# A change to a kernel

A Trainium2 kernel in raw Bass. Each change is traced through the code before it is run; then its result is given, and at the end why.

## The inputs

From the reference program:

~~~python
D_MODEL = 1024
BATCH = 1
SEQ = 256
DEPTH = 2
CHUNK = 64
Q_BLOCK = 128
MLA_HEADS = 8
MLA_Q_LORA = 384
MLA_KV_LORA = 256
MLA_NOPE_DIM = 64
MLA_ROPE_DIM = 32
MLA_V_DIM = 64
ROPE_THETA = 10000.0
SWA_Q_HEADS = 8
SWA_KV_HEADS = 2
SWA_HEAD_DIM = 64
SWA_WINDOW = 128
SWA_WINDOW_CHUNKS = SWA_WINDOW // CHUNK
DENSE_FF = 2816
N_EXPERTS = 8
TOP_K = 2
EXPERT_FF = 3584
N_DENSE = (DEPTH + 1) // 2
N_MOE = DEPTH // 2
N_BRANCHES = 2
RMS_EPS = 1e-6
NEG_INF = -1e30
IN_SIZES = (
    MLA_Q_LORA,
    MLA_KV_LORA,
    MLA_ROPE_DIM,
    SWA_Q_HEADS * SWA_HEAD_DIM,
    SWA_KV_HEADS * SWA_HEAD_DIM,
    SWA_KV_HEADS * SWA_HEAD_DIM,
    N_BRANCHES * D_MODEL,
)
IN_COLS = sum(IN_SIZES)
IN_OFFSETS = [int(v) for v in np.cumsum(IN_SIZES)[:-1]]
kernel_name = "hybrid_mla_swa_sink_moe_streaming"
_drawn_inputs = setup_inputs
def setup_inputs(seed: int = 0) -> dict:
    key = jax.random.key(seed)
    ks = jax.random.split(key, 32)
    f32 = jnp.float32
    def nrm(k, shape, fan_in):
        return jax.random.normal(k, shape, f32) * (fan_in ** -0.5)
    def gain(k, shape):
        return 1.0 + 0.1 * jax.random.normal(k, shape, f32)
    return {
        "x": jax.random.normal(ks[0], (BATCH, SEQ, D_MODEL), f32),
        "g_attn_norm": gain(ks[1], (DEPTH, D_MODEL)),
        "w_in": nrm(ks[2], (DEPTH, D_MODEL, IN_COLS), D_MODEL),
        "b_gate": 0.1 * jax.random.normal(ks[3], (DEPTH, N_BRANCHES * D_MODEL), f32),
        "g_q_norm": gain(ks[4], (DEPTH, MLA_Q_LORA)),
        "w_q_up": nrm(ks[5], (DEPTH, MLA_Q_LORA, MLA_HEADS * (MLA_NOPE_DIM + MLA_ROPE_DIM)), MLA_Q_LORA),
        "g_kv_norm": gain(ks[6], (DEPTH, MLA_KV_LORA)),
        "w_kv_up": nrm(ks[7], (DEPTH, MLA_KV_LORA, MLA_HEADS * (MLA_NOPE_DIM + MLA_V_DIM)), MLA_KV_LORA),
        "sinks": jax.random.normal(ks[8], (DEPTH, SWA_Q_HEADS), f32),
        "w_br_mla": nrm(ks[9], (DEPTH, MLA_HEADS * MLA_V_DIM, D_MODEL), MLA_HEADS * MLA_V_DIM),
        "w_br_swa": nrm(ks[10], (DEPTH, SWA_Q_HEADS * SWA_HEAD_DIM, D_MODEL), SWA_Q_HEADS * SWA_HEAD_DIM),
        "w_out": nrm(ks[11], (DEPTH, D_MODEL, D_MODEL), D_MODEL),
        "g_ffn_norm": gain(ks[12], (DEPTH, D_MODEL)),
        "dense_w_gate": nrm(ks[13], (N_DENSE, D_MODEL, DENSE_FF), D_MODEL),
        "dense_w_up": nrm(ks[14], (N_DENSE, D_MODEL, DENSE_FF), D_MODEL),
        "dense_w_down": nrm(ks[15], (N_DENSE, DENSE_FF, D_MODEL), DENSE_FF),
        "w_router": nrm(ks[16], (N_MOE, D_MODEL, N_EXPERTS), D_MODEL),
        "moe_w_gate": nrm(ks[17], (N_MOE, N_EXPERTS, D_MODEL, EXPERT_FF), D_MODEL),
        "moe_w_up": nrm(ks[18], (N_MOE, N_EXPERTS, D_MODEL, EXPERT_FF), D_MODEL),
        "moe_w_down": nrm(ks[19], (N_MOE, N_EXPERTS, EXPERT_FF, D_MODEL), EXPERT_FF),
        "g_final": gain(ks[20], (D_MODEL,)),
    }
def setup_inputs(seed=0):
    import zlib
    import numpy as np
    out = dict(_drawn_inputs(seed))
    spreads = {}
    factors = {'g_q_norm': 3.485, 'sinks': 2.873}
    for name, (base, spread) in spreads.items():
        noise = np.random.default_rng([zlib.crc32(name.encode()), seed]).standard_normal(out[name].shape)
        drawn = base * np.exp(spread * noise) if base else spread * noise
        out[name] = __import__('jax').numpy.asarray(drawn.astype(out[name].dtype))
    for name, factor in factors.items():
        out[name] = (out[name] * factor).astype(out[name].dtype)
    return out
~~~

## The kernel

This version passes the check below. Parts that the changes do not touch are left out, as marked.

~~~python
from contextlib import ExitStack
import concourse.bass as bass
from concourse import mybir
F32 = mybir.dt.float32
F32R = mybir.dt.float32r
I32 = mybir.dt.int32
ALU = mybir.AluOpType
ACT = mybir.ActivationFunctionType
AX = mybir.AxisListType.X
P = 128
D = 1024
SEQ = 256
NB = SEQ // P
KD = D // P
# ... lines 15 to 40 left out
S, SE = 3, 4
N = 512
# ... lines 43 to 62 left out
G_LAYER = KD + KQ + KKV + KD
G_ATTN, G_Q, G_KV, G_FFN = 0, KD, KD + KQ, KD + KQ + KKV
# ... lines 65 to 77 left out
def trunk(nc, x, w_in, b_gate, w_q_up, w_kv_up, sinks, w_br_mla, w_br_swa, w_out, dense_w_gate, dense_w_up,
# ... lines 79 to 82 left out
    def rows(w, k0, kt, c0, n):
        units.append((w[k0 * P:(k0 + kt) * P, c0:c0 + n].rearrange("(k p) n -> p k n", p=P), kt, n))
# ... lines 85 to 124 left out
    with ExitStack() as ctx:
        used = [(nc.sbuf_base + 31) // 32 * 32]
        def place(name, shape, dt, offset=None):
# ... lines 128 to 130 left out
            if offset is None:
# ... lines 132 to 135 left out
        def sem(name):
            return ctx.enter_context(nc.semaphore(name))
# ... lines 138 to 147 left out
        hTh = place("hTh", [P, KD, SEQ], F32R)
        hTl = place("hTl", [P, KD, SEQ], F32R)
# ... lines 150 to 167 left out
        heTh = place("heTh", [P, KD, P], F32R, o_g)
        heTl = place("heTl", [P, KD, P], F32R, o_g + 4096)
# ... lines 170 to 174 left out
        xT = place("xT", [P, KD + KD * SEQ], F32, o_g)
# ... lines 176 to 204 left out
        wr = place("wr", [P, KD, NE], F32)
        wrg = place("wrg", [P, KD * NE + P - NE], F32)
# ... lines 207 to 227 left out
        A = [ctx.enter_context(nc.psum_tensor(f"A{i}", [P, N], F32)) for i in range(4)]
# ... lines 229 to 232 left out
        before = cst[:, K_BEFORE:K_BEFORE + P]
# ... lines 234 to 258 left out
        norm_T, norm_hi, norm_lo = sem("norm_T"), sem("norm_hi"), sem("norm_lo")
        def split_of(n, k):
            return KD * (NORM_AT[n] - 1) + k
# ... lines 262 to 287 left out
        he_hi, he_lo = sem("he_hi"), sem("he_lo")
# ... lines 289 to 297 left out
        def times(e, per):
            return 0 if e is None else e * per
# ... lines 300 to 309 left out
        def split_hi(act, u, e=None):
# ... lines 311 to 313 left out
            if g is not None and g >= SE:
# ... lines 315 to 320 left out
        def split_lo(dve, u, e=None):
            n = UNIT if u >= UM else units[u][1] * units[u][2]
            dve.wait_ge(hi_done, u + 1 + times(e, EU))
            hi, lo = split_slot(u, e)
            nc.vector.tensor_tensor(lo[:, :n], raw[:, u % R, :n], hi[:, :n].bitcast(F32), ALU.subtract
# ... lines 326 to 333 left out
        def split_tile(u, kk, n, c0=0, width=None, e=None):
            a = kk * n + c0
            b = a + (n if width is None else width)
            hi, lo = split_slot(u, e)
            return hi[:, a:b], lo[:, a:b]
        def product(o, hi, lo, wh, wl, start, stop):
            nc.tensor.matmul(o, hi, wh, start=start, stop=False)
            nc.tensor.matmul(o, hi, wl, start=False, stop=False)
            return nc.tensor.matmul(o, lo, wh, start=False, stop=stop)
# ... lines 343 to 348 left out
        BR = [[A[:2], A[2:]], [DN, T]]
        MB = A[:2] + T
        KV = [A[:2], DN]
        QB = T + A[:2] + T + DN
        QT_ORDER = [0, 1, 4, 5, 2, 3, 6, 7]
        OUT = [DN, A[2:]]
        COUNTS = [A[2]] + DN
        def turned_bank(j):
            return T[1] if j == EG else T[(j - 1) % 2]
        def turned(j, b):
            return T[b] if j < DG else A[2 + b]
        def down_order(j):
            if j < DG:
                return [(b, h, [DN, T][b][h]) for b in range(NB) for h in range(2)]
            return [(b, h, A[2 * b + h]) for h in range(2) for b in range(NB)]
        block = ctx.enter_context(nc.Block())
        @block.sync
        def _(sp):
# ... lines 367 to 369 left out
            def load_turned(i, k0, k1):
                c = slice(0 if k0 == 0 else KD + k0 * SEQ, KD + k1 * SEQ)
                sp.dma_start(xT[:, c], x_turned[:, c]).then_inc(turned_landed[i], 16)
            def load(u, dst_u, src, kt, n, e=None):
                if u >= R:
                    sp.wait_ge(lo_done, u - R + 1 + times(e, EU))
                sp.dma_start(raw[:, dst_u, :kt * n].rearrange("p (k n) -> p k n", k=kt), src
                             ).then_inc(raw_landed[dst_u], 16)
            for u, (src, kt, n) in enumerate(units):
                if u == 0:
                    load_turned(0, 0, 2)
                if u < HALVED:
# ... lines 382 to 385 left out
                    if u == 0:
                        load_turned(2, 4, KD)
                else:
                    load(u, u % R, src, kt, n)
# ... lines 390 to 397 left out
            def expert_loads(base, e):
# ... lines 399 to 401 left out
                def take(src, kt, n):
                    nonlocal i
                    load(base + i, (base + i) % R, src, kt, n, e)
# ... lines 405 to 425 left out
        def _(act):
# ... lines 427 to 441 left out
            def norm_high(n, gains, fills=range(4)):
                for i in fills:
                    act.wait_ge(norm_T, 4 * (NORM_AT[n] - 2) + i + 1)
                    for kk in range(2):
                        k = 2 * i + kk
                        nc.scalar.activation(hTh[:, k, :], TB[i][:, kk * SEQ:(kk + 1) * SEQ], ACT.Copy,
                                             scale=gcol[:, gains + k:gains + k + 1]).then_inc(norm_hi, 1)
            def turned_high(k0, k1):
                for k in range(k0, k1):
                    nc.scalar.activation(hTh[:, k, :], xT[:, KD + k * SEQ:KD + (k + 1) * SEQ], ACT.Copy,
                                         scale=xT[:, k:k + 1]).then_inc(norm_hi, 1)
# ... lines 453 to 461 left out
            for l in range(DEPTH):
# ... lines 463 to 465 left out
                else:
# ... lines 467 to 471 left out
                    turned_high(4, KD)
# ... lines 473 to 482 left out
                for g, (c0, n) in enumerate(PROJ):
# ... lines 484 to 487 left out
                    nc.scalar.activation(pj[:, 0, c0:c0 + n], A[2 * (g % 2)][:, :n], ACT.Copy,
# ... lines 489 to 520 left out
                for i in range(2):
# ... lines 522 to 524 left out
                    nc.scalar.activation(qn[:, 0, 4 * i:4 * i + 4, :], [A, DN][i][0][:, :4 * QK], ACT.Copy,
# ... lines 526 to 528 left out
                for n in range(2):
                    kv = A[n][:].rearrange("p (h c) -> p h c", h=4)
# ... lines 531 to 538 left out
                def exps(f):
# ... lines 540 to 544 left out
                    for i, h in enumerate(heads):
                        s = sx[:, f % 2, i * w:(i + 1) * w]
                        scores = s if kind else A[f % 2][:, i * w:(i + 1) * w]
# ... lines 548 to 587 left out
                for i in range(4):
                    lead.to(at[l, "out"] + (1 if i < 2 else 3))
                    act.wait_ge(mg_T[l], i + 1)
                    nc.scalar.activation(hTh[:, 2 * i:2 * i + 2, :], MB[i][:].rearrange("p (k t) -> p k t", k=2),
# ... lines 592 to 598 left out
                if l == 0:
                    u0 = at[0, "ffn"]
                    for j in range(DG + 1):
# ... lines 602 to 604 left out
                        if j < DG:
                            act.wait_ge(unit_used, u + 2)
                            for b in range(NB):
                                if j:
                                    act.wait_ge(ff_ready[0], NB * (j - 1) + b + 1)
                                nc.scalar.activation(sg[:, b, :n], A[b][:, :n], ACT.Silu, scale=st[:, 12 + b:13 + b]
# ... lines 611 to 655 left out
            def tokens_high(i, n, e, bank):
                act.wait_ge(gathered, 2 * n + i + 1 + e * 2)
                for kk in range(4):
                    k = 4 * i + kk
                    c = G_LAYER + G_FFN + k
                    nc.scalar.activation(heTh[:, k, :], bank[:, kk * P:(kk + 1) * P], ACT.Copy,
                                         scale=gcol[:, c:c + 1]).then_inc(he_hi, 1)
            def expert(base, n, e, following):
                ahead = Lead(act, split_hi, base, base + EU + (S if following else 0), e)
                ahead.next += S
                for j in range(EG + 1):
# ... lines 667 to 681 left out
                    if j < EG:
# ... lines 683 to 685 left out
                        nc.scalar.activation(sg[:, j % 2, :], A[j % 2][:], ACT.Silu).then_inc(silu_done[1], 1)
# ... lines 687 to 723 left out
            act.wait_ge(routed, 1)
            more = act.value_load(flag[0:1, 0:1], min_val=0, max_val=1)
            with act.If(more < 1):
                last_root()
            with act.Else():
                act.wait_ge(unit_used, UM + NE * EU)
                with act.Fori(0, NE) as e:
                    split_head(UM + NE * EU, e)
                    head(NE, e)
                    expert(UM + NE * EU, NE, e, False)
                act.wait_ge(x_added[1], X_AGAIN + 4 * NE)
                last_root()
        @block.vector
        def _(dve):
            own = [0]
            def done(ins):
                own[0] += 1
                ins.then_inc(dve_own, 1)
                return own[0]
            def settle():
                dve.wait_ge(dve_own, own[0])
            lead = Lead(dve, split_lo, HALVED, UM)
            def turned_low(k0, k1):
                for k in range(k0, k1):
                    dve.wait_ge(norm_hi, split_of(0, k + 1))
                    nc.vector.scalar_tensor_tensor(hTl[:, k, :], xT[:, KD + k * SEQ:KD + (k + 1) * SEQ], xT[:, k:k + 1],
                                                   hTh[:, k, :].bitcast(F32), ALU.mult, ALU.subtract
                                                   ).then_inc(norm_lo, 1)
            def first_low(u, half, ready, signal):
                dve.wait_ge(ready, u + 1)
                c = slice(half * 2 * N, (half + 1) * 2 * N)
                nc.vector.tensor_tensor(wlo[:, u, c], raw[:, u, c], whi[:, u, c].bitcast(F32), ALU.subtract
                                        ).then_inc(signal, 1)
            def invert(n):
                dve.wait_ge(norm_root, NORM_AT[n])
                nc.vector.reciprocal(st[:, 12:14], st[:, 2:4]).then_inc(norm_inv, 1)
# ... lines 760 to 768 stand in the diff
            nc.vector.memset(ones[:], 1.0).then_inc(ones_set, 1)
            nc.vector.memset(eps[:], EPS).then_inc(ones_set, 1)
            for l in range(DEPTH):
                if l:
                    norm_low(1, G_LAYER + G_ATTN)
                else:
                    for i in range(2):
                        turned_low(2 * i, 2 * i + 2)
                        first_low(0, i, (first_hi, hi_done)[i], (first_lo, lo_done)[i])
                    turned_low(4, KD)
                    for i in range(2):
                        first_low(1, i, (first_hi, hi_done)[i], (first_lo, lo_done)[i])
                lead.to(at[l, "in"] + (2 if l else 3))
                invert(l)
                for g, (c0, n) in enumerate(PROJ):
                    u = at[l, "in"] + 2 * g + 1
                    lead.to(u + 3)
                    dve.wait_ge(unit_used, u + 1)
                    nc.vector.tensor_scalar(pj[:, 1, c0:c0 + n], A[2 * (g % 2) + 1][:, :n], st[:, 13:14], None,
                                            ALU.mult).then_inc(proj_dve[l], 1)
                for i in range(3):
                    dve.wait_ge(lat_hi[l], min(2 * i + 2, KQ + KKV))
                    for kk in range(2 if i < 2 else 1):
                        k = 2 * i + kk
                        c = l * G_LAYER + G_Q + k
                        nc.vector.scalar_tensor_tensor(
                            latTl[:, k, :], TB[i][:, kk * SEQ:(kk + 1) * SEQ], gcol[:, c:c + 1],
                            latTh[:, k, :].bitcast(F32), ALU.mult, ALU.subtract).then_inc(lat_lo[l], 1)
                dve.wait_ge(proj_act[l], 3)
                dve.wait_ge(proj_dve[l], 3)
                def rope(x1, x2, cos, sin, t, o1, o2, outs):
                    done(nc.vector.tensor_tensor(t[0], x1, cos, ALU.mult))
                    done(nc.vector.tensor_tensor(t[1], x2, sin, ALU.mult))
                    done(nc.vector.tensor_tensor(t[2], x1, sin, ALU.mult))
                    done(nc.vector.tensor_tensor(t[3], x2, cos, ALU.mult))
                    settle()
# ... lines 805 to 818 left out
                def gate_add(g):
# ... lines 820 to 822 left out
                    for b in range(NB):
                        nc.vector.scalar_tensor_tensor(gates[:, g, b, :], A[2 + b][:], st[:, 12 + b:13 + b],
# ... lines 825 to 831 left out
                for i in range(2):
# ... lines 833 to 835 left out
                    nc.vector.tensor_scalar(qn[:, 1, 4 * i:4 * i + 4, :], [A, DN][i][1][:, :4 * QK].rearrange(
# ... lines 837 to 854 left out
                def mask_max(f):
# ... lines 856 to 859 left out
                    sc = A[f % 2][:].rearrange("p (h k) -> p h k", h=nh)
# ... lines 861 to 924 left out
                def merged_low(half):
                    for i in range(2 * half, 2 * half + 2):
                        lead.to(at[l, "out"] + (1 if i < 2 else 3))
                        dve.wait_ge(mg_hi[l], i + 1)
                        nc.vector.tensor_tensor(hTl[:, 2 * i:2 * i + 2, :],
                                                MB[i][:].rearrange("p (k t) -> p k t", k=2),
                                                hTh[:, 2 * i:2 * i + 2, :].bitcast(F32), ALU.subtract
                                                ).then_inc(mg_lo[l], 1)
                for kind in range(2):
                    for n in range(2):
                        if l == 1 and kind == n == 0:
                            dve.wait_ge(router_landed, 16)
                            c = G_LAYER + G_FFN
                            nc.vector.memset(wrg[:, KD * NE:], 0.0).then_inc(wr_gained, 1)
                            nc.vector.tensor_tensor(wrg[:, :KD * NE].rearrange("p (k e) -> p k e", k=KD), wr[:],
                                                    gcol[:, c:c + KD].unsqueeze(2).broadcast_to([P, KD, NE]),
# ... lines 941 to 969 left out
                if l == 0:
# ... lines 971 to 973 left out
                    for j in range(DG + 1):
# ... lines 975 to 985 left out
                        if j < DG:
                            lead.to(u + 6)
                            dve.wait_ge(unit_used, u + 4)
                            for b in range(NB):
# ... lines 990 to 992 left out
                                nc.vector.scalar_tensor_tensor(av[:, b, :n], A[2 + b][:, :n], st[:, 12 + b:13 + b],
# ... lines 994 to 997 left out
                        for g in {0: [], DG - 1: [], DG: [DG - 1, DG]}.get(j, [j]):
                            if g == DG:
                                lead.to(at[1, "in"] + 1)
                            for i, (b, h, bank) in enumerate(down_order(g)):
# ... lines 1002 to 1007 left out
                                nc.vector.tensor_tensor(c, bank[:], c, ALU.add).then_inc(x_added[0], 1)
# ... lines 1009 to 1013 left out
            def rank_block(b):
                dve.wait_ge(logits_done, b + 1)
                done(nc.vector.tensor_copy(lg[:, b], A[b][:, :NE]))
# ... lines 1017 to 1047 left out
            dve.wait_ge(counted, NB + 1)
            done(nc.vector.tensor_reduce(most[:], COUNTS[NB][:, :NE], AX, ALU.max))
            settle()
            nc.vector.sem_inc(lmax_ready, 1)
            nc.vector.tensor_scalar(flag[:], most[:], float(P), None, ALU.is_gt).then_inc(routed, 1)
            def combine():
                dve.wait_ge(lexp_done, NB)
                done(nc.vector.tensor_tensor(pe8[:], pe8[:], mask[:], ALU.mult))
                settle()
                done(nc.vector.tensor_reduce(psum8[:], pe8[:], AX, ALU.add))
                settle()
                done(nc.vector.reciprocal(psum8[:], psum8[:]))
                settle()
                nc.vector.tensor_tensor(comb[:], pe8[:], psum8[:].unsqueeze(2).broadcast_to([P, NB, NE]), ALU.mult
                                        ).then_inc(comb_ready, 1)
            def choose(turn, col, chosen_before):
                nc.vector.tensor_copy(posc[:], pos[:, :, bass.ds(col, 1)].rearrange("p b a -> p (b a)")
                                      ).then_inc(selected, 1)
                dve.wait_ge(selected, chosen_before + 1)
                for b in range(NB):
                    nc.vector.tensor_scalar(pick[:, b], cst[:, K_IOTA + turn * P:K_IOTA + (turn + 1) * P],
                                            posc[:, b:b + 1], None, ALU.is_equal).then_inc(picked, 1)
            def weigh(turn, col, chosen_before, placed=False):
                if not placed:
                    nc.vector.tensor_copy(posc[:], pos[:, :, bass.ds(col, 1)].rearrange("p b a -> p (b a)")
                                          ).then_inc(selected, 1)
                nc.vector.tensor_copy(combc[:], comb[:, :, bass.ds(col, 1)].rearrange("p b a -> p (b a)")
                                      ).then_inc(selected, 1)
                dve.wait_ge(selected, chosen_before + (1 if placed else 2))
                for b in range(NB):
                    nc.vector.tensor_scalar(cw[:, b], cst[:, K_IOTA + turn * P:K_IOTA + (turn + 1) * P],
                                            posc[:, b:b + 1], combc[:, b:b + 1], ALU.is_equal, ALU.mult
                                            ).then_inc(weighed, 1)
            def add_back(b, r):
                dve.wait_ge(back_landed, 16 * 2 * NB)
                dve.wait_ge(weights_known, 1)
                dve.wait_ge(x_added[1], 4 + 2 * b + r)
# ... lines 1085 to 1093 stand in the diff
                        heTh[:, k, :].bitcast(F32), ALU.mult, ALU.subtract).then_inc(he_lo, 1)
            def add_spread(b, banks, full, value, added):
                for h in range(2):
                    dve.wait_ge(full, value + h)
                    c = xs[:, b, h * N:(h + 1) * N]
                    nc.vector.tensor_tensor(c, banks[h][:], c, ALU.add).then_inc(added, 1)
            def expert(base, n, e, following):
                ahead = Lead(dve, split_lo, base, base + EU + (S if following else 0), e)
                ahead.next += S
                for j in range(EG + 1):
                    u = base + group_at(j)
                    ahead.to(u + (5 if j < EG else 2))
                    if j:
                        dve.wait_ge(ff_hi[1], EG * n + j + e * EG)
                        nc.vector.tensor_tensor(aTl[:, (j - 1) % 2], turned_bank(j)[:].rearrange("p (k t) -> p k t", k=4),
                                                aTh[:, (j - 1) % 2].bitcast(F32), ALU.subtract).then_inc(ff_lo[1], 1)
                    if n == 0 and e == 0 and j == 0:
                        combine()
                    if n == 0 and e == NE - 2 and j == EG - 2:
                        weigh(0, NE - 1, 0)
                    if j < EG:
                        ahead.to(u + (7 if j < EG - 1 else 6))
                        dve.wait_ge(unit_used, u + 4 + e * EU)
                        dve.wait_ge(silu_done[1], EG * n + j + 1 + e * EG)
                        nc.vector.tensor_tensor(av[:, j % 2], A[2 + j % 2][:], sg[:, j % 2], ALU.mult
                                                ).then_inc(ff_ready[1], 1)
                    if n == 0 and e == NE - 1 and 3 <= j < 3 + 2 * NB:
                        add_back((j - 3) // 2, (j - 3) % 2)
                    if following and j >= EG - 1:
                        ahead.to(u + (7 if j < EG else 3))
                        tokens_low(j - EG + 1, n + 1, e, T[0])
                ahead.to(base + EU + S)
                if n == 0 and e:
                    dve.wait_ge(rows_landed_out, 16 * e)
                dve.wait_ge(unit_used, base + EU + e * EU)
                nc.vector.tensor_copy(oe[:, N:], DN[1][:]).then_inc(oe_dve, 1)
            for i in range(2):
# ... lines 1131 to 1134 left out
            def last_adds():
                dve.wait_ge(x_added[1], X_AGAIN)
                for b in range(NB):
                    add_spread(b, A[2 * b:], last_full, 2 * b + 1, last_added)
            def last_rows():
                dve.wait_ge(gfin_landed, 16)
                for b in range(NB):
                    dve.wait_ge(norm_root, NORM_AT[4] + b)
                    nc.vector.reciprocal(st[:, 12 + b:13 + b], st[:, 8 + b:9 + b]).then_inc(norm_inv, 1)
                    dve.wait_ge(norm_inv, NORM_AT[4] + b)
                    nc.vector.scalar_tensor_tensor(gout[:, b, :], xs[:, b, :], st[:, 12 + b:13 + b], gfin[:],
                                                   ALU.mult, ALU.mult).then_inc(rows_ready, 1)
            more = dve.value_load(flag[0:1, 0:1], min_val=0, max_val=1)
            with dve.If(more < 1):
                last_adds()
                last_rows()
            with dve.Else():
                last_adds()
                with dve.Fori(0, NE) as e:
                    choose(1, e, 2 + e * 2)
                    weigh(1, e, 3 + e * 2, True)
                    Lead(dve, split_lo, UM + NE * EU, UM + NE * EU + S, e).to(UM + NE * EU + S)
                    for i in range(2):
                        tokens_low(i, NE, e, T[i])
                    expert(UM + NE * EU, NE, e, False)
                    for b in range(NB):
                        add_spread(b, DN, oe_full, 2 * b + 1 + e * 4, x_added[1])
                dve.wait_ge(x_added[1], X_AGAIN + 4 * NE)
                last_rows()
        @block.tensor
        def _(pe):
            def turn_x(n, x_there, halves):
                for i in range(4):
                    if i % 2 == 0:
                        pe.wait_ge(x_there, halves[i // 2])
                    for kk in range(2):
                        for b in range(NB):
                            k = 2 * i + kk
# ... lines 1173 to 1191 stand in the diff
            def first_unit(u, n):
                for half in range(2):
                    pe.wait_ge(norm_lo, split_of(0, 4 * u + 2 * half + 2))
                    if u + half == 0:
                        stir(5)
                    pe.wait_ge(lo_done if half else first_lo, u + 1)
                    for b in range(NB):
                        for kk in range(2):
                            k = 4 * u + 2 * half + kk
                            wh, wl = split_tile(u, 2 * half + kk, n)
                            last = product(A[b][:, :n], hTh[:, k, b * P:(b + 1) * P], hTl[:, k, b * P:(b + 1) * P],
                                           wh, wl, k == 0, k == KD - 1)
                last.then_inc(unit_used, 1)
            pe.wait_ge(ones_set, 1)
            stir(12)
            for l in range(DEPTH):
                if l:
                    turn_x(1, x_added[0], (X_DENSE - 2, X_DENSE))
                for g, (c0, n) in enumerate(PROJ):
                    u = at[l, "in"] + 2 * g
                    if g == 2:
                        pe.wait_ge(proj_act[l], 1)
                        pe.wait_ge(proj_dve[l], 1)
                    for h in range(2):
# ... lines 1216 to 1223 stand in the diff
                    pe.wait_ge(const_landed, 16)
                for i in range(3):
                    for kk in range(2 if i < 2 else 1):
                        k = 2 * i + kk
                        for b in range(NB):
                            last = nc.tensor.transpose(TB[i][:, (kk * NB + b) * P:(kk * NB + b + 1) * P],
                                                       pj[:, b, k * P:(k + 1) * P], ident)
                    last.then_inc(lat_T[l], 1)
                for h in range(2):
                    columns(at[l, "gate0"] + h, 4 * h, 4, KD, N, hTh, hTl, A[2:])
                pe.wait_ge(lat_lo[l], KQ + KKV)
                pe.wait_ge(proj_act[l], 3)
                pe.wait_ge(proj_dve[l], 3)
                pe.wait_ge(kdup_done[l], 2)
                for i in range(3):
                    for s in range(2):
                        for b in range(NB):
                            c = C_QS + (2 * i + s) * P
                            src = pj[:, b, c:c + P] if i < 2 else kdup[:, b, s].rearrange("p r d -> p (r d)")
                            last = nc.tensor.transpose([T[0], T[1], DN[1]][i][:, (s * NB + b) * P:(s * NB + b + 1) * P],
                                                       src, ident)
                    last.then_inc(win_T[l], 1)
                for i in range(2):
                    if i:
                        pe.wait_ge(win_act[l], 2)
                    columns(at[l, "q"] + i, 0, KQ, KQ, 4 * QK, latTh, latTl, [A, DN][i])
                def half_unit(i):
                    u, b = at[l, "gate"] + i // 2, i % 2
                    if u < at[l, "br"]:
                        if i % 4 == 0:
                            pe.wait_ge(gate_added[l], 2 + i // 2)
                        block_of(u, b, 4 * (u - at[l, "gate"]) % KD, 4, KD, N, hTh, hTl, A[2 + b])
                    else:
                        if b == 0:
                            pe.wait_ge(masked[l], NF - MLA_FILLS)
                            pe.wait_ge(o_lo[l], 2)
                        block_of(u, b, 0, 4, 4, N, oTh[:, 0], oTl[:, 0], BR[0][0][b])
# ... lines 1261 to 1275 left out
                for i in range(QT_FILLS):
                    bank, fill = QB[i], QT_ORDER[i]
# ... lines 1278 to 1286 left out
                    for s in range(2):
                        for b in range(NB):
                            o = (s * NB + b) * P
                            src = (qn if fill < 4 else kn)[:, b, 2 * (fill % 4) + s, :]
                            last = nc.tensor.transpose(bank[0:QK, o:o + P], src, ident)
                    last.then_inc(qk_T[l], 1)
                def scores(f):
# ... lines 1294 to 1298 left out
                    for i, h in enumerate(heads):
                        o = A[f % 2][:, i * w:(i + 1) * w]
# ... lines 1301 to 1306 left out
                def paired_scores(f):
                    w = NB * P
                    pe.wait_ge(masked[l], f - MLA_FILLS)
                    for i in range(len(FILLS[f][2])):
                        for side in range(2):
                            h = FILLS[f + side][2][i]
                            r = slice(SW_D * side, SW_D * side + SW_D)
                            last = nc.tensor.matmul(A[side][:, i * w:(i + 1) * w], sqT[r, h // 2, P:NB * P],
# ... lines 1315 to 1363 left out
                        if FILLS[f + 2][:2] != (1, 1):
                            scores(f + 2)
                        elif f % 2 == 0:
                            paired_scores(f + 2)
                    half_unit(f + 2)
                    if 0 < f <= MLA_FILLS:
                        values(f - 1)
                    elif f > MLA_FILLS and f % 2 == 0:
                        paired_values(f - 2)
                paired_values(NF - 2)
                def branch(kind, n, b):
                    block_of(at[l, "br"] + 2 * kind + n, b, 0, 4, 4, N, oTh[:, kind], oTl[:, kind], BR[kind][n][b])
                def turn_merged(half):
                    pe.wait_ge(merged[l], NB * (1 + half))
                    for i in range(2 * half, 2 * half + 2):
                        for kk in range(2):
                            for b in range(NB):
                                k = 2 * i + kk
                                last = nc.tensor.transpose(MB[i][:, (kk * NB + b) * P:(kk * NB + b + 1) * P],
                                                           mg[:, b, k * P:(k + 1) * P], ident)
                        last.then_inc(mg_T[l], 1)
                def projected(n, half):
                    pe.wait_ge(mg_lo[l], 2 * half + 2)
                    columns(at[l, "out"] + 2 * half + n, 4 * half, 4, KD, N, hTh, hTl, OUT[n])
                pe.wait_ge(gate_added[l], 8)
                branch(0, 1, 0)
                branch(0, 1, 1)
                pe.wait_ge(o_lo[l], 4)
                branch(1, 0, 0)
                branch(1, 0, 1)
                branch(1, 1, 0)
                turn_merged(0)
                branch(1, 1, 1)
                projected(0, 0)
                turn_merged(1)
                projected(1, 0)
                projected(0, 1)
# ... lines 1401 to 1407 stand in the diff
                            pe.wait_ge(ff_ready[0], NB * DG)
                        for b in range(NB):
                            pe.wait_ge(ff_ready[0], NB * (j - 1) + b + 1)
                            for k in range(m // P):
                                last = nc.tensor.transpose(turned(j, b)[:, k * P:(k + 1) * P], av[:, b, k * P:(k + 1) * P],
                                                           ident)
                            last.then_inc(ff_T[0], 1)
                    u0 = at[0, "ffn"]
                    pe.wait_ge(x_added[0], 4)
                    for j in range(DG + 1):
                        n = min(N, FF - j * N)
                        u = u0 + group_at(j)
                        if j < DG:
# ... lines 1421 to 1428 stand in the diff
                                pe.wait_ge(x_added[0], 4 + 4 * (j - 1))
                            if j < DG:
                                turn_dense(j)
                        if j < DG:
                            if j:
                                pe.wait_ge(ff_ready[0], NB * j)
                            for h in range(2):
                                columns(u + 2 + h, 4 * h, 4, KD, n, hTh, hTl, A[2:])
                        if j:
                            pe.wait_ge(ff_lo[0], NB * j)
                            ud = u0 + down_at(j - 1, DG)
                            kt = m // P
                            for r in range(kt // 2):
                                pe.wait_ge(lo_done, ud + r + 1)
                                for i, (b, h, bank) in enumerate(down_order(j)):
                                    for kk in range(2):
                                        k = 2 * r + kk
                                        wh, wl = split_tile(ud + r, kk, D, h * N, N)
                                        last = product(bank[:], aTh[:, b, k, :], aTl[:, b, k, :], wh, wl,
                                                       k == 0, k == kt - 1)
                                    if i == 3:
                                        last.then_inc(unit_used, 1)
                                    elif k == kt - 1:
                                        last.then_inc(down_done, 1)
                                if j == DG - 1 and r == 0:
                                    turn_dense(DG)
            def last_projected(b, kks):
                for kk in kks:
                    wh, wl = split_tile(UM - 1, kk, N)
                    last = product(OUT[1][b][:], hTh[:, 4 + kk, b * P:(b + 1) * P], hTl[:, 4 + kk, b * P:(b + 1) * P],
                                   wh, wl, False, kk == 3)
                return last
            def turn_rows(h, b):
                for kk in range(4):
                    k = 4 * h + kk
                    last = nc.tensor.transpose(TB[2 * h + b][:, kk * P:(kk + 1) * P], xs[:, b, k * P:(k + 1) * P], ident)
                last.then_inc(norm_T, 1)
            def logits(h, b):
                pe.wait_ge(turned_out, 2 * h + b + 1)
                for kk in range(4):
                    k = 4 * h + kk
                    last = nc.tensor.matmul(A[b][:, :P], xf[:, h, b, kk], wrg[:, k * NE:k * NE + P], start=k == 0,
                                            stop=k == KD - 1)
# ... lines 1472 to 1477 left out
                turn_rows(0, b)
            last_projected(1, range(2))
            pe.wait_ge(x_added[1], 3)
            turn_rows(1, 0)
            last_projected(1, range(2, 4)).then_inc(unit_used, 1)
            pe.wait_ge(wr_gained, 2)
            logits(0, 0)
            logits(1, 0)
            pe.wait_ge(x_added[1], 4)
            turn_rows(1, 1)
            logits(0, 1)
            logits(1, 1)
            pe.wait_ge(mask_ready, 1)
            c0, c1, call = (bank[:, :NE] for bank in COUNTS)
            nc.tensor.matmul(c0, before, mask[:, 0, :], start=True, stop=True).then_inc(counted, 1)
            stir(6)
            nc.tensor.matmul(c1, ones[:], mask[:, 0, :], start=True, stop=False)
            pe.wait_ge(mask_ready, 2)
            nc.tensor.matmul(c1, before, mask[:, 1, :], start=False, stop=True).then_inc(counted, 1)
            nc.tensor.matmul(call, ones[:], mask[:, 0, :], start=True, stop=False)
            nc.tensor.matmul(call, ones[:], mask[:, 1, :], start=False, stop=True).then_inc(counted, 1)
            def gather(i, n, e):
                pe.wait_ge(picked, 2 * spreads(n, e))
                for kk in range(4):
                    k = 4 * i + kk
                    for b in range(NB):
                        last = nc.tensor.matmul(T[i][:, kk * P:(kk + 1) * P], xn[:, b, k * P:(k + 1) * P],
                                                pick[:, b], start=b == 0, stop=b == NB - 1)
                last.then_inc(gathered, 1)
            def turn_tokens(i, e):
                pe.wait_ge(he_landed, 16 * e)
                for kk in range(4):
                    k = 4 * i + kk
                    last = nc.tensor.transpose(T[0][:, kk * P:(kk + 1) * P], he[:, k * P:(k + 1) * P], ident)
                last.then_inc(gathered, 1)
            def spread(b, banks, full):
                for h in range(2):
# ... lines 1515 to 1524 stand in the diff
                def turn_gated(j):
                    q = (j - 1) % 2
                    pe.wait_ge(ff_ready[1], EG * n + j + e * EG)
                    if j == 2 and spreads_here(n, e):
                        pe.wait_ge(cw_out, spreads(n, e))
                    if j > 2:
                        pe.wait_ge(ff_lo[1], EG * n + j - (2 if j < EG else 1) + e * EG)
                    for k in range(4):
                        last = nc.tensor.transpose(turned_bank(j)[:, k * P:(k + 1) * P], av[:, q, k * P:(k + 1) * P], ident)
                    last.then_inc(ff_T[1], 1)
                for j in range(EG + 1):
                    u = base + group_at(j)
                    if j < EG:
# ... lines 1538 to 1546 stand in the diff
                            turn_gated(j)
                    if j == 1 and spreads_here(n, e):
                        pe.wait_ge(weighed, NB * spreads(n, e))
                        for b in range(NB):
                            last = nc.tensor.transpose(T[1][:, b * P:(b + 1) * P], cw[:, b], ident)
                        last.then_inc(cw_T, 1)
                    if following and j == EG:
                        pe.wait_ge(he_lo, 8 * n + 12 + e * 8)
                        turn_tokens(1, e + 1)
                    if j < EG:
                        if j >= 2:
                            pe.wait_ge(ff_ready[1], EG * n + j - 1 + e * EG)
                        for h in range(2):
                            products(u + 2 + h, h, A[2 + j % 2])
                    if following and j == EG - 1:
                        pe.wait_ge(ff_lo[1], EG * n + EG - 2 + e * EG)
                        turn_tokens(0, e + 1)
                    if j:
                        if n == 0 and e and j == 1:
                            pe.wait_ge(oe_act, e)
                            pe.wait_ge(oe_dve, e)
                        pe.wait_ge(ff_lo[1], EG * n + j + e * EG)
                        ud = base + down_at(j - 1, EG)
                        for i in range(2):
                            pe.wait_ge(lo_done, ud + i + 1 + e * EU)
                            for kk in range(2):
                                k = 2 * i + kk
                                for h in range(2):
                                    wh, wl = split_tile(ud + i, kk, D, h * N, N, e)
                                    last = product(DN[h][:], aTh[:, q, k, :], aTl[:, q, k, :], wh, wl,
                                                   j == 1 and k == 0, j == EG and k == 3)
                            last.then_inc(unit_used, 1)
                            if j == EG - 1 and i == 0:
                                turn_gated(EG)
            def head(n, e):
                for i in range(2):
                    gather(i, n, e)
# ... lines 1584 to 1590 left out
            for b in range(NB):
                spread(b, A[2 * b:], last_full)
# ... lines 1593 to 1677 left out
def turned_input(x, g_attn_norm):
    import numpy as np
    return np.concatenate([g_attn_norm[0].reshape(KD, P).T,
                           x[0].T.reshape(KD, P, SEQ).transpose(1, 0, 2).reshape(P, KD * SEQ)], axis=1)
# ... lines 1682 to 1720 left out
def kernel(**inputs):
# ... lines 1722 to 1731 left out
    args.append(nc.dram_tensor("in_x_turned", (P, KD + KD * SEQ), F32, kind="ExternalInput").ap())
# ... lines 1733 to 1744 left out
~~~

## The check

Each version is built for the chip and then run in the instruction-level simulator with its race detector on. The run must end, and the outputs must be finite and agree with the reference within bounds. A version can fail by a data race, a semaphore race, a deadlock, NaN or inf, wrong values, a read of memory that it has not written, or a refusal by the build. The simulator fills memory that was never written with NaN and refuses most reads of bytes that still belong to an earlier tile. The race detector takes semaphore waits and drains, with what follows from them, as order. Queue order serves between TensorE's matmuls and transposes, except in the row-tile case below; on another engine it does not order a compute instruction's write after an earlier compute instruction's read, whatever the distance. It also counts as data races, when nothing orders them, two engines on one PSUM bank and 32-partition quadrant, reads included; two matmuls from different row tiles of one tiling mode into one bank and quadrant; and two Pool instructions in which different Q7 cores both read or both write the same 16 partitions, the cores being counted from each operand's start partition. A wait on an engine's compute instruction covers its earlier compute instructions. Most reads of SBUF or PSUM bytes last written under another tensor's name are refused, padding included.

## Change 1, to the kernel above

~~~diff
--- before.py
+++ after.py
@@ -760,9 +760,9 @@
                 dve.wait_ge(norm_inv, NORM_AT[n])
             def norm_low(n, gains, fills=range(4)):
                 for i in fills:
-                    dve.wait_ge(norm_hi, split_of(n, 2 * i + 2))
                     for kk in range(2):
                         k = 2 * i + kk
+                        dve.wait_ge(norm_hi, split_of(n, k + 1))
                         nc.vector.scalar_tensor_tensor(
                             hTl[:, k, :], TB[i][:, kk * SEQ:(kk + 1) * SEQ], gcol[:, gains + k:gains + k + 1],
                             hTh[:, k, :].bitcast(F32), ALU.mult, ALU.subtract).then_inc(norm_lo, 1)
@@ -1085,9 +1085,9 @@
                 nc.vector.scalar_tensor_tensor(xs[:, b, :], back[b][:, r, :], back_w[:, r, b:b + 1], xs[:, b, :],
                                                ALU.mult, ALU.add).then_inc(x_added[1], 1)
             def tokens_low(i, n, e, bank):
-                dve.wait_ge(he_hi, 8 * n + 4 * i + 4 + e * 8)
                 for kk in range(4):
                     k = 4 * i + kk
+                    dve.wait_ge(he_hi, 8 * n + k + 1 + e * 8)
                     c = G_LAYER + G_FFN + k
                     nc.vector.scalar_tensor_tensor(
                         heTl[:, k, :], bank[:, kk * P:(kk + 1) * P], gcol[:, c:c + 1],
@@ -1173,19 +1173,21 @@
                             last = nc.tensor.transpose(TB[i][:, (kk * NB + b) * P:(kk * NB + b + 1) * P],
                                                        xs[:, b, k * P:(k + 1) * P], ident)
                     last.then_inc(norm_T, 1)
-            def block_of(u, b, kt0, kt, total, n, hi, lo, bank):
+            def block_of(u, b, kt0, kt, total, n, hi, lo, bank, border=None):
                 if b == 0:
                     pe.wait_ge(lo_done, u + 1)
                 for kk in range(kt):
                     k = kt0 + kk
+                    if b == 0 and border is not None:
+                        pe.wait_ge(norm_lo, split_of(border, k + 1))
                     wh, wl = split_tile(u, kk, n)
                     last = product(bank[:, :n], hi[:, k, b * P:(b + 1) * P], lo[:, k, b * P:(b + 1) * P],
                                    wh, wl, k == 0, k == total - 1)
                 if b == NB - 1:
                     last.then_inc(unit_used, 1)
-            def columns(u, kt0, kt, total, n, hi, lo, banks):
+            def columns(u, kt0, kt, total, n, hi, lo, banks, border=None):
                 for b in range(NB):
-                    block_of(u, b, kt0, kt, total, n, hi, lo, banks[b])
+                    block_of(u, b, kt0, kt, total, n, hi, lo, banks[b], border)
             def stir(count):
                 for i in range(count):
                     nc.tensor.matmul(A[3][:, 0:P], ones[:], ones[:], start=True, stop=True)
@@ -1216,8 +1218,9 @@
                         if u + h < HALVED:
                             first_unit(u + h, n)
                             continue
-                        pe.wait_ge(norm_lo, split_of(l, 4 * (h + 1)))
-                        columns(u + h, 4 * h, 4, KD, n, hTh, hTl, A[2 * (g % 2):])
+                        if g or not l:
+                            pe.wait_ge(norm_lo, split_of(l, 4 * (h + 1)))
+                        columns(u + h, 4 * h, 4, KD, n, hTh, hTl, A[2 * (g % 2):], None if g or not l else l)
                 pe.wait_ge(proj_act[l], 2)
                 pe.wait_ge(proj_dve[l], 2)
                 if l == 0:
@@ -1401,7 +1404,6 @@
                 if l == 0:
                     projected(1, 1)
                     turn_x(2, x_added[0], (2, 4))
-                    pe.wait_ge(norm_lo, split_of(2, 4))
                     def turn_dense(j):
                         m = min(N, FF - (j - 1) * N)
                         if j == DG:
@@ -1421,8 +1423,7 @@
                             if j:
                                 pe.wait_ge(silu_done[0], NB * j)
                             for h in range(2):
-                                pe.wait_ge(norm_lo, split_of(2, 4 * (h + 1)))
-                                columns(u + h, 4 * h, 4, KD, n, hTh, hTl, A)
+                                columns(u + h, 4 * h, 4, KD, n, hTh, hTl, A, None if j else 2)
                         if j:
                             m = min(N, FF - (j - 1) * N)
                             if 1 < j < DG:
@@ -1515,10 +1516,12 @@
                     nc.tensor.matmul(banks[h][:], cwT[:, b * P:(b + 1) * P], oe[:, h * N:(h + 1) * N],
                                      start=True, stop=True).then_inc(full, 1)
             def expert(base, n, e, following):
-                def products(u, h, bank):
+                def products(u, h, bank, border=False):
                     pe.wait_ge(lo_done, u + 1 + e * EU)
                     for kk in range(4):
                         k = 4 * h + kk
+                        if border:
+                            pe.wait_ge(he_lo, 8 * n + k + 1 + e * 8)
                         wh, wl = split_tile(u, kk, N, e=e)
                         last = product(bank[:], heTh[:, k, :], heTl[:, k, :], wh, wl, k == 0, k == KD - 1)
                     last.then_inc(unit_used, 1)
@@ -1538,9 +1541,7 @@
                         if j >= 2:
                             pe.wait_ge(silu_done[1], EG * n + j - 1 + e * EG)
                         for h in range(2):
-                            if j == 0:
-                                pe.wait_ge(he_lo, 8 * n + 4 * h + 4 + e * 8)
-                            products(u + h, h, A[j % 2])
+                            products(u + h, h, A[j % 2], j == 0)
                     if j:
                         q = (j - 1) % 2
                         if j < EG:
~~~

### Trace

1. The hunks in the diff's order.
- `norm_low` (DVE): the wait on `norm_hi` moves inside the `kk` loop; `split_of(n, 2*i+2)` becomes `split_of(n, k+1)`. Touches PSUM `TB[i]`, `hTh`, `hTl`, `norm_lo`.
- `tokens_low` (DVE): the wait on `he_hi` moves inside the `kk` loop; `8n+4i+4+8e` becomes `8n+k+1+8e`. Touches PSUM `bank` (`T[0]` or `T[i]`), `heTh`, `heTl`, `he_lo`.
- `block_of`, `columns` (PE): new argument `border`; for `b == 0`, a wait on `norm_lo` at `split_of(border, k+1)` before each product.
- PROJ loop (PE): for `l == 1`, `g == 0` the group wait on `norm_lo` is replaced by `border = 1`. Banks `A[0]`, `A[1]`.
- After `turn_x(2, ...)`: `pe.wait_ge(norm_lo, split_of(2, 4))` is removed.
- Dense gate (PE): the group wait is replaced by `border = 2` at `j == 0`. Banks `A[0]`, `A[1]`.
- `products` (PE): new argument `border`, a per-`k` wait on `he_lo`.
- Expert loop (PE): the `he_lo` wait at `j == 0` is replaced by `border = (j == 0)`.

2. `norm_low`, SBUF data. Let `B = KD*(NORM_AT[n]-1)`, so `split_of(n, k) = B + k`. The lines defining `NORM_AT` are left out; both sides use the same `B`. ScalarE's `norm_high` writes `hTh[:, k, :]` with `.then_inc(norm_hi, 1)` once per `k`. After `k = 0` the count is `B+1`, after `k = 3` it is `B+4`, after `k = 7` it is `B+8`. DVE's trip `k` reads `hTh[:, k, :]` after `norm_hi >= B+k+1`. Is the high part complete when it is read? The new wait value is exactly that activation's increment, so the read of `hTh` is ordered. Only ScalarE increments `norm_hi` in the printed lines, so each value is met by one increment.

3. `norm_low`, PSUM. Both engines read the same tile: ScalarE reads `TB[i][:, kk * SEQ:(kk + 1) * SEQ]` and DVE reads the same expression. With `SEQ = 256`, `kk = 0` is fp32 columns 0 to 255 (bytes 0 to 1023) and `kk = 1` is columns 256 to 511 (bytes 1024 to 2047). The definition of `TB` is left out. `turn_x` writes `TB[i][:, (kk*NB+b)*P : ...]` up to column 512, and `A` is `[P, N]` fp32 with `N = 512`: 2 KiB per partition, one bank. Both operands span all 128 partitions, so all four quadrants.

4. Order of those reads, by hand for `i = 0`.
- ScalarE: waits `norm_T`, reads `TB[0]` columns 0 to 255 (count `B+1`), then reads `TB[0]` columns 256 to 511 (count `B+2`) with no wait between them.
- Old DVE: waited for `B+2` before either read, so both ScalarE reads of `TB[0]` had finished.
- New DVE: `k = 0` waits for `B+1` and reads `TB[0]` columns 0 to 255.

Does anything order DVE's `k = 0` read against ScalarE's `k = 1` read? DVE has not waited for `B+2`. ScalarE waits only on `norm_T`, once per `i`, ahead of both activations, and not on `norm_lo`. The pair is unordered. The same holds for `i = 2` (`k = 4` waits `B+5` while ScalarE's `k = 5` reads `TB[2]`) and `i = 3` (`k = 6` waits `B+7`, ScalarE's `k = 7` reads `TB[3]`). The Trainium skill's page "PSUM — Partial Sum Buffer" states that a ScalarE read and a VectorE read on one bank and quadrant collide, even at disjoint columns. The check counts two engines on one bank and quadrant as a data race, reads included. `norm_low(1, G_LAYER + G_ATTN)` is a printed call that runs unconditionally at `l == 1`. The call for `n = 2` lies in left-out lines. The conflict is present on every run.

5. `tokens_low`. ScalarE's `tokens_high` waits on `gathered` once, then reads `bank[:, kk*P:(kk+1)*P]` four times, 128 columns each, filling one 512-column tile, with `he_hi` raised after each. For `n = 0`, `e = 0`, `i = 0`, DVE's waits are 1, 2, 3, 4, where the old wait was 4. The `heTh[:, k, :]` read is covered by value `k+1`. Is the bank free? DVE's `kk = 0` read follows only ScalarE's first activation, while `kk = 1, 2, 3` still read the same bank without a wait on DVE. Only `kk = 3` (value 4) is clear of ScalarE. For `i = 1` the waits are 5 to 8 with the same overlap, and the prefetch through `T[0]` at `j >= EG-1` repeats it for each following expert. This is a second bank conflict, later in the program.

6. `block_of` with `border`, `l = 1`, `g = 0`. For `h = 0`, `b = 0` the waits are `B+1` to `B+4`; for `h = 1` they are `B+5` to `B+8`. DVE raises `norm_lo` once per `hTl[:, k, :]`. Since that DVE instruction waited on `norm_hi >= B+k+1`, `hTh[:, k, :]` is covered as well. `b = 1` follows the wait for `B+4` in the PE queue. For `g >= 1` the old waits stay. SBUF inputs close on `pe.wait_ge(norm_lo, split_of(border, k + 1))`.

7. Do the earlier PE writes into `A[0]` and `A[1]` meet readers of `TB`? The first product now starts after `norm_lo >= B+1` instead of `B+4`. If `TB[0]` or `TB[1]` were `A[0]` or `A[1]`, it would overwrite a bank still being read. The membership of `TB` is left out, so this stays open and the verdict does not rest on it. At layer 1 the last readers of `A[0]`, `A[1]` are the down adds, and `turn_x(1, x_added[0], (X_DENSE - 2, X_DENSE))` waits on them first.

8. The removed wait `split_of(2, 4)` and the dense gate. The block removed holds that single wait. Between it and the gate at `j = 0` the printed PE lines are only `pe.wait_ge(x_added[0], 4)`. The gate's `b = 0` waits run `B+1` to `B+4`, then `B+5` to `B+8`. The up projection at `j = 0` into `A[2:]` comes after `B+8` in the PE queue. For `j >= 1` the dropped waits were already met at `j = 0`. Each `hTl` read has its wait.

9. `products` with `border`. At `j = 0`, `n = 0`, `e = 0`: waits 1 to 4 for `h = 0`, 5 to 8 for `h = 1`; the old values were 4 and 8, matching the last of each group. For `e = 7` the values are 57 to 64. `he_lo` rises once per `heTl[:, k, :]`. The up products at `j = 0` come after value 8. The target `A[0]` is not `T`, since `MB = A[:2] + T` lists them as separate tiles.

10. Deadlock. Every new wait value is at most the old one on the same semaphore, or equals the last value of the old group, and no increment moved. No new cycle can form. No operand, shape or allocation changed, so the build has nothing new to refuse.

11. Weighing. First comes the conflict of step 4: ScalarE's read of `TB[i]` for `kk = 1` and DVE's read for `kk = 0` have no order between them, at the first call of `norm_low`. Step 5's conflict on `T` comes after it. The possible overlap of step 7 ranks below both, being unconfirmed. The forecast is a data race of the PSUM bank kind, reported before any output is compared.

Verdict before the run: it fails with a data race (chance of passing: 3 in 100).

### Result

The version failed with a data race.

~~~text
PsumBankConflict: PSUM bank conflict (core 0): DVE READ(T0) and the earlier Activation READ(T0) both use PSUM bank 4, partitions 0-31, and nothing orders them: the earlier instruction is Activation instruction #142 and engine DVE is only synchronized with Activation instructions through #141.
Prior Instruction I-1512 : ACT Activation out=[dt.float32r@hTh_57_set+256:[[2048, 128], [1, 256]]] in=[dt.float32@T0_set+256:[[512, 128], [1, 256]], 0, dt.float32@gcol_95_set+14:[[42, 128], [1, 1]], 0] func=ActivationFunctionType.Copy  update:S[norm_hi]++1
Current Instruction I-4114 : DVE TensorScalarPtr wait:S[norm_hi]>=9 out=[dt.float32r@hTl_58_set:[[2048, 128], [1, 256]]] in=[dt.float32@T0_set:[[512, 128], [1, 256]], dt.float32@gcol_95_set+13:[[42, 128], [1, 1]], dt.float32@hTh_57_set:[[2048, 128], [1, 256]]] op0=AluOpType.mult reverse0=False op1=AluOpType.subtract reverse1=False apply_transpose=False is_tensor_scalar_addr=False is_scalar_tensor_tensor=True is_tensor_tensor_scan=False negate_second_output=False  update:S[norm_lo]++1
~~~

## Trying a fix

Step 4 found this fault: DVE's wait `norm_hi>=9` covers Activation #141, while #142 still reads T0 at +256, bank 4. Gains column 13 points to the feed-forward norm, likely `n = 2`. Step 5's slip in `tokens_low` is mended too; the TensorE waits stay.

~~~diff
--- before.py
+++ after.py
@@ -761,7 +761,7 @@
             def norm_low(n, gains, fills=range(4)):
                 for i in fills:
+                    dve.wait_ge(norm_hi, split_of(n, 2 * i + 2))
                     for kk in range(2):
                         k = 2 * i + kk
-                        dve.wait_ge(norm_hi, split_of(n, k + 1))
                         nc.vector.scalar_tensor_tensor(
                             hTl[:, k, :], TB[i][:, kk * SEQ:(kk + 1) * SEQ], gcol[:, gains + k:gains + k + 1],
@@ -1086,7 +1086,7 @@
                                                ALU.mult, ALU.add).then_inc(x_added[1], 1)
             def tokens_low(i, n, e, bank):
+                dve.wait_ge(he_hi, 8 * n + 4 * i + 4 + e * 8)
                 for kk in range(4):
                     k = 4 * i + kk
-                    dve.wait_ge(he_hi, 8 * n + k + 1 + e * 8)
                     c = G_LAYER + G_FFN + k
                     nc.vector.scalar_tensor_tensor(
~~~

DVE now enters a bank only after ScalarE's last read of it: two activations in `norm_low`, four in `tokens_low`. The per-tile TensorE waits on `norm_lo` and `he_lo` remain, and each covers both halves of its tile. TensorE may now write `A[0]` while DVE reads the turned banks; `T` is separate, and the left-out rest of `TB` is likely outside `A[:2]`. That leaves a small risk. Chance of passing: 92 in 100.

The patched version passed the check.

The run confirms that the patched version passes; it was not run on a chip. The patch cures the fault: DVE enters a bank after ScalarE's last read of it. It gives up the two finer DVE waits, so DVE's work on a bank no longer overlaps ScalarE's later reads there. The `tokens_low` hunk was not tested alone; step 5's reading of the printed functions is what calls for it. The forecast's remark on `TB` guesses at left-out lines.

## Why change 1 failed

The deciding rule is that accesses by two engines to one PSUM bank and 32-partition quadrant must be ordered, reads included, even at disjoint columns. The check counts an unordered pair as a data race, and the Trainium skill's page "PSUM — Partial Sum Buffer" asks for the same order. Before the change, the wait at `split_of(n, 2 * i + 2)` protected these reads.

A chip could be harmed too, where the two reads overlap in time: the page reports a `PSUM_COLLISION` error and mostly wrong data for colliding readers.

The trace in hindsight. Step 4 decided it. The message gives `B = 8` for the call it reports and shows that `TB[0]` is `T0`, a fact step 3 lacked because `TB` is left out. That call is likely the one for `n = 2`, which step 4 places in left-out lines; the printed layer-1 call has the same overlap but runs later.

Step 8's "only `pe.wait_ge(x_added[0], 4)`" is too wide as worded: the body of `turn_dense` and, under `if j:`, the `silu_done[0]` wait also stand there. Neither runs before the gate at `j = 0`, so the step's conclusion on order holds.

Step 7 rested on left-out lines. The patched version keeps every `border` wait and passes, so the check found no conflict there. Step 5's overlap was not reported by any run of its own; the patched version no longer has it.

To carry over. When a wait between two engines is made finer, check whether both access one PSUM bank and quadrant. Every pair of their accesses there needs an order, reads included; a wait that covers only the SBUF slice consumed does not give it.
